# Router logits in the mix phase: transposed two-half accumulation, PSUM evacuation and a summing matmul, with the matching reordering on the vector and tensor engines

A Trainium2 kernel in raw Bass, reviewed for correctness before it was run.

## The reference

~~~python
import math
import jax, jax.numpy as jnp
from jax import lax
import numpy as np
D_MODEL = 1024
BATCH = 1
SEQ = 1024
DEPTH = 1
CHUNK = 64
N_META = 16
D_MIX = D_MODEL
D_A = D_MIX // 2
HEAD_A = 64
H_A = D_A // HEAD_A
LORA_W = 64
LORA_A = 64
LORA_G = 128
DECAY_SCALE = math.exp(-0.5)
GN_EPS_A = 64e-5
D_B = D_MIX - D_A
H_B = 4
HEAD_B = D_B // H_B
ROPE_BASE = 10000.0
GN_EPS_B = 1e-5
P_A = 3 * D_A + LORA_W + LORA_A + LORA_G
P_B = 4 * D_B
P_IN = P_A + P_B
N_GROUPS = 4
EXPERTS_PER_GROUP = 8
N_EXPERTS = N_GROUPS * EXPERTS_PER_GROUP
TOP_K = 2
D_EXPERT = 512
MOE_BLOCK = 128
NORM_EPS = 1e-6
kernel_name = 'hybrid_rwkv7_retention_hmoe'
def rmsnorm(x, g):
    xf = x.astype(jnp.float32)
    y = xf * lax.rsqrt(jnp.mean(xf * xf, axis=-1, keepdims=True) + NORM_EPS)
    return (y * g.astype(jnp.float32)).astype(x.dtype)
def head_norm(y, eps):
    mean = jnp.mean(y, axis=-1, keepdims=True)
    var = jnp.mean(jnp.square(y - mean), axis=-1, keepdims=True)
    return (y - mean) * lax.rsqrt(var + eps)
def rwkv7_mix(z, mu, decay_w0, decay_up, iclr_a0, iclr_up, gate_up, k_k, k_a, r_k, ln_w, ln_b):
    zf = z.astype(jnp.float32)
    z_prev = jnp.pad(zf, ((0, 0), (1, 0), (0, 0)))[:, :-1]
    zs = zf + (z_prev - zf) * mu
    offs = [D_A, 2 * D_A, 3 * D_A, 3 * D_A + LORA_W, 3 * D_A + LORA_W + LORA_A]
    r, k, v, w_lo, a_lo, g_lo = jnp.split(zs, offs, axis=-1)
    log_w = -DECAY_SCALE * jax.nn.sigmoid(decay_w0 + jnp.tanh(w_lo) @ decay_up)
    a = jax.nn.sigmoid(iclr_a0 + a_lo @ iclr_up)
    g = jax.nn.sigmoid(g_lo) @ gate_up
    B_, L_, _ = r.shape
    hs = lambda t: t.reshape(B_, L_, H_A, HEAD_A)
    r, k, v, a, log_w = hs(r), hs(k), hs(v), hs(a), hs(log_w)
    kk = k * k_k.reshape(H_A, HEAD_A)
    kk = kk / jnp.maximum(jnp.sqrt(jnp.sum(kk * kk, axis=-1, keepdims=True)), 1e-12)
    k = k * (1.0 + (a - 1.0) * k_a.reshape(H_A, HEAD_A))
    w = jnp.exp(log_w)
    def step(S, inp):
        r_t, w_t, k_t, v_t, kk_t, b_t = inp
        S = (S * w_t[:, :, None, :]
             + jnp.einsum('bhvk,bhk->bhv', S, -kk_t)[..., None] * b_t[:, :, None, :]
             + v_t[..., None] * k_t[:, :, None, :])
        return S, jnp.einsum('bhvk,bhk->bhv', S, r_t)
    xs = tuple(jnp.moveaxis(t, 1, 0) for t in (r, w, k, v, kk, kk * a))
    S0 = jnp.zeros((B_, H_A, HEAD_A, HEAD_A), jnp.float32)
    _, y = lax.scan(step, S0, xs)
    y = jnp.moveaxis(y, 0, 1)
    y = head_norm(y, GN_EPS_A).reshape(B_, L_, D_A) * ln_w + ln_b
    bonus = jnp.sum(r * k * r_k.reshape(H_A, HEAD_A), axis=-1, keepdims=True) * v
    return (y + bonus.reshape(B_, L_, D_A)) * g
def retention_mix(z, gn_w):
    zf = z.astype(jnp.float32)
    q, k, v, g = jnp.split(zf, 4, axis=-1)
    B_, L_, _ = q.shape
    q = q.reshape(B_, L_, H_B, HEAD_B)
    k = k.reshape(B_, L_, H_B, HEAD_B)
    v = v.reshape(B_, L_, H_B, HEAD_B)
    pos = jnp.arange(L_, dtype=jnp.float32)
    inv_freq = ROPE_BASE ** (-jnp.arange(0, HEAD_B, 2, dtype=jnp.float32) / HEAD_B)
    ang = pos[:, None] * inv_freq[None, :]
    cos = jnp.cos(ang)[None, :, None, :]
    sin = jnp.sin(ang)[None, :, None, :]
    def rope(t):
        t1, t2 = jnp.split(t, 2, axis=-1)
        return jnp.concatenate([t1 * cos - t2 * sin, t1 * sin + t2 * cos], axis=-1)
    q = rope(q)
    k = rope(k) * (HEAD_B ** -0.5)
    pad = (-L_) % CHUNK
    n_chunks = (L_ + pad) // CHUNK
    def chunked(t):
        t = jnp.pad(t, ((0, 0), (pad, 0), (0, 0), (0, 0)))
        return t.reshape(B_, n_chunks, CHUNK, H_B, HEAD_B).transpose(1, 0, 3, 2, 4)
    qc, kc, vc = chunked(q), chunked(k), chunked(v)
    log_gamma = jnp.log1p(-jnp.exp2(-5.0 - jnp.arange(H_B, dtype=jnp.float32)))
    idx = jnp.arange(CHUNK)
    rel = idx[:, None] - idx[None, :]
    decay_in = jnp.where(rel >= 0, jnp.exp(log_gamma[:, None, None] * jnp.maximum(rel, 0).astype(jnp.float32)), 0.0)
    q_decay = jnp.exp(log_gamma[:, None] * (idx + 1).astype(jnp.float32))
    k_decay = jnp.exp(log_gamma[:, None] * (CHUNK - 1 - idx).astype(jnp.float32))
    chunk_decay = jnp.exp(log_gamma * CHUNK)
    scores = jnp.einsum('nbhcd,nbhmd->nbhcm', qc, kc) * decay_in
    inner = jnp.einsum('nbhcm,nbhme->nbhce', scores, vc)
    def step(R, inp):
        q_c, k_c, v_c = inp
        cross = jnp.einsum('bhcd,bhde->bhce', q_c, R) * q_decay[None, :, :, None]
        R = R * chunk_decay[None, :, None, None] + jnp.einsum('bhmd,bhme->bhde', k_c * k_decay[None, :, :, None], v_c)
        return R, cross
    R0 = jnp.zeros((B_, H_B, HEAD_B, HEAD_B), jnp.float32)
    _, cross = lax.scan(step, R0, (qc, kc, vc))
    y = (inner + cross).transpose(1, 0, 3, 2, 4).reshape(B_, n_chunks * CHUNK, H_B, HEAD_B)[:, pad:]
    y = head_norm(y, GN_EPS_B).reshape(B_, L_, D_B) * gn_w
    return y * jax.nn.silu(g)
def hier_moe(u, w_rg, b_rg, w_re, b_re, w_gate, w_up, w_down):
    B_, L_, D_ = u.shape
    T = B_ * L_
    uf = u.reshape(T, D_)
    group_prob = jax.nn.softmax((uf @ w_rg).astype(jnp.float32) + b_rg.astype(jnp.float32), axis=-1)
    g_p, g_idx = lax.top_k(group_prob, 1)
    exp_logits = ((uf @ w_re).astype(jnp.float32) + b_re.astype(jnp.float32)).reshape(T, N_GROUPS, EXPERTS_PER_GROUP)
    exp_logits = exp_logits[jnp.arange(T), g_idx[:, 0]]
    e_p, e_idx = lax.top_k(jax.nn.softmax(exp_logits, axis=-1), TOP_K)
    weight = g_p * e_p / jnp.sum(e_p, axis=-1, keepdims=True)
    expert = g_idx * EXPERTS_PER_GROUP + e_idx
    n_assign = T * TOP_K
    e_flat = expert.reshape(-1).astype(jnp.int32)
    w_flat = weight.reshape(-1)
    tok_flat = jnp.repeat(jnp.arange(T, dtype=jnp.int32), TOP_K)
    order = jnp.argsort(e_flat)
    e_s, w_s, tok_s = e_flat[order], w_flat[order], tok_flat[order]
    counts = jnp.zeros((N_EXPERTS,), jnp.int32).at[e_flat].add(1)
    padded = (counts + MOE_BLOCK - 1) // MOE_BLOCK * MOE_BLOCK
    pad_end = jnp.cumsum(padded)
    pad_start = pad_end - padded
    raw_start = jnp.cumsum(counts) - counts
    dest = pad_start[e_s] + jnp.arange(n_assign, dtype=jnp.int32) - raw_start[e_s]
    n_blocks = -(-(n_assign + N_EXPERTS * (MOE_BLOCK - 1)) // MOE_BLOCK)
    n_rows = n_blocks * MOE_BLOCK
    row_tok = jnp.zeros((n_rows,), jnp.int32).at[dest].set(tok_s)
    row_w = jnp.zeros((n_rows,), jnp.float32).at[dest].set(w_s)
    block_expert = jnp.minimum(jnp.searchsorted(pad_end, jnp.arange(n_blocks, dtype=jnp.int32) * MOE_BLOCK, side='right'), N_EXPERTS - 1)
    x_rows = uf[row_tok].reshape(n_blocks, MOE_BLOCK, D_)
    def run_block(args):
        xb, e = args
        hid = jax.nn.silu(xb @ w_gate[e]) * (xb @ w_up[e])
        return hid @ w_down[e]
    y_rows = lax.map(run_block, (x_rows, block_expert)).reshape(n_rows, D_)
    out = jnp.zeros((T, D_), u.dtype).at[row_tok].add(y_rows * row_w[:, None].astype(u.dtype))
    return out.reshape(B_, L_, D_)
def setup_inputs(seed: int = 0) -> dict:
    key = jax.random.key(seed)
    ks = iter(jax.random.split(key, 32))
    f32 = jnp.float32
    nrm = lambda shape, scale: jax.random.normal(next(ks), shape, f32) * scale
    D = D_MODEL
    return {
        'x': nrm((BATCH, SEQ, D), 1.0),
        'meta_tokens': nrm((N_META, D), 1.0),
        'norm_mix': 1.0 + nrm((DEPTH, D), 0.02),
        'w_in': nrm((DEPTH, D, P_IN), D ** -0.5),
        'shift_mu': jax.random.uniform(next(ks), (DEPTH, P_A), f32, 0.1, 0.9),
        'decay_w0': jax.random.uniform(next(ks), (DEPTH, D_A), f32, -3.0, 3.0),
        'decay_up': nrm((DEPTH, LORA_W, D_A), 0.5 * LORA_W ** -0.5),
        'iclr_a0': nrm((DEPTH, D_A), 0.5),
        'iclr_up': nrm((DEPTH, LORA_A, D_A), 0.5 * LORA_A ** -0.5),
        'gate_up': nrm((DEPTH, LORA_G, D_A), LORA_G ** -0.5),
        'k_k': 0.85 + nrm((DEPTH, D_A), 0.05),
        'k_a': 1.0 + nrm((DEPTH, D_A), 0.05),
        'r_k': nrm((DEPTH, D_A), 0.1),
        'ln_w_a': 1.0 + nrm((DEPTH, D_A), 0.02),
        'ln_b_a': nrm((DEPTH, D_A), 0.02),
        'gn_w_b': 1.0 + nrm((DEPTH, D_B), 0.02),
        'w_out': nrm((DEPTH, D_MIX, D), D_MIX ** -0.5),
        'norm_ffn': 1.0 + nrm((DEPTH, D), 0.02),
        'router_group_w': nrm((DEPTH, D, N_GROUPS), D ** -0.5),
        'router_group_b': nrm((DEPTH, N_GROUPS), 0.01),
        'router_expert_w': nrm((DEPTH, D, N_EXPERTS), D ** -0.5),
        'router_expert_b': nrm((DEPTH, N_EXPERTS), 0.01),
        'moe_w_gate': nrm((DEPTH, N_EXPERTS, D, D_EXPERT), D ** -0.5),
        'moe_w_up': nrm((DEPTH, N_EXPERTS, D, D_EXPERT), D ** -0.5),
        'moe_w_down': nrm((DEPTH, N_EXPERTS, D_EXPERT, D), D_EXPERT ** -0.5),
        'norm_final': 1.0 + nrm((D,), 0.02),
    }
def reference(x, meta_tokens, norm_mix, w_in, shift_mu, decay_w0, decay_up, iclr_a0, iclr_up, gate_up,
              k_k, k_a, r_k, ln_w_a, ln_b_a, gn_w_b, w_out, norm_ffn, router_group_w, router_group_b,
              router_expert_w, router_expert_b, moe_w_gate, moe_w_up, moe_w_down, norm_final):
    B_ = x.shape[0]
    meta = jnp.broadcast_to(meta_tokens[None].astype(x.dtype), (B_, N_META, x.shape[-1]))
    h = jnp.concatenate([meta, x], axis=1)
    for i in range(DEPTH):
        u = rmsnorm(h, norm_mix[i])
        z = u @ w_in[i]
        y_a = rwkv7_mix(z[..., :P_A], shift_mu[i], decay_w0[i], decay_up[i], iclr_a0[i], iclr_up[i], gate_up[i],
                        k_k[i], k_a[i], r_k[i], ln_w_a[i], ln_b_a[i])
        y_b = retention_mix(z[..., P_A:], gn_w_b[i])
        mixed = jnp.concatenate([y_a, y_b], axis=-1).astype(h.dtype)
        h = h + mixed @ w_out[i]
        u = rmsnorm(h, norm_ffn[i])
        h = h + hier_moe(u, router_group_w[i], router_group_b[i], router_expert_w[i], router_expert_b[i],
                         moe_w_gate[i], moe_w_up[i], moe_w_down[i])
    return rmsnorm(h, norm_final)[:, N_META:]
_drawn_inputs = setup_inputs
def setup_inputs(seed=0):
    import zlib
    import numpy as np
    out = dict(_drawn_inputs(seed))
    spreads = {}
    factors = {'k_k': 12.132,
     'ln_w_a': 11.381,
     'ln_b_a': 12.337,
     'gn_w_b': 9.553,
     'router_group_b': 19.445,
     'router_expert_b': 21.707,
     'norm_final': 7.85,
     'norm_ffn': 3.857}
    for name, (base, spread) in spreads.items():
        noise = np.random.default_rng([zlib.crc32(name.encode()), seed]).standard_normal(out[name].shape)
        drawn = base * np.exp(spread * noise) if base else spread * noise
        out[name] = __import__('jax').numpy.asarray(drawn.astype(out[name].dtype))
    for name, factor in factors.items():
        out[name] = (out[name] * factor).astype(out[name].dtype)
    return out
~~~

## The kernel before

This version passed the check below.

Parts that the change does not touch are left out, as marked.

~~~python
from contextlib import ExitStack
import math
import numpy as np
import concourse.bass as bass
from concourse import mybir
F32, F32R, I32 = mybir.dt.float32, mybir.dt.float32r, mybir.dt.int32
ACT = mybir.ActivationFunctionType
ALU = mybir.AluOpType
X = mybir.AxisListType.X
P = 128
D = 1024
KD = D // P
SEQ = 1024
N_META = 16
NT = SEQ // P + 1
NTX = SEQ // P
TOK = N_META + SEQ
ROWS = NT * P
C = 64
DA, HA, HEAD_A = 512, 8, 64
DB, HB, HEAD_B = 512, 4, 128
PA, PB = 3 * DA + 256, 4 * DB
PIN = PA + PB
N_GROUPS, PER_GROUP, NE = 4, 8, 32
NR = N_GROUPS + NE
DE = 512
KE = DE // P
DECAY = math.exp(-0.5)
EXTRA = (2 * SEQ - 1) // P
NBLK = NE + EXTRA
SUB = 16
BLOCKS = [("w", 0), ("g", 0)] + [(kind, q) for q in range(4) for kind in "krv"]
BLOCKS += [(kind, p) for qk in "qk" for p in range(2) for kind in (f"{qk}a", f"{qk}b")]
BLOCKS += [("rg", i) for i in range(4)] + [("rv", i) for i in range(4)]
NB = len(BLOCKS)
SHIFTED = 14
RANGES = ((0, 352), (352, 696), (696, TOK))
UNITS = [(n, r) for r in range(3) for n in range(2)] + [(n, r) for n in range(2, NB) for r in range(3)]
UNIT_NO = {u: i for i, u in enumerate(UNITS)}
Z_BANKS = 3
FM_ROWS = ("decay_w0", "iclr_a0", "k_k", "k_a", "r_k", "gn_w_b")
FM_NAMES = ("a", "b", "k", "r", "q", "kr")
TM_NAMES = ("v", "a", "bh", "kh", "kd", "rv", "rg", "gate", "bonus")
TM_META = ("v", "bh", "kh", "kd", "rv")
# ... lines 45 to 50 left out
M_ROWS = {"ld_t": 1, "ld": 2, "ak_t": 3, "inv_1": 4, "inv_2": 5, "inv_3": 6, "inv_4": 7, "inv": 8}
M_PRODUCTS = {"g": 1, "memory": 2, "q": 3, "l2": 4, "l4": 5, "l8": 6, "inv4": 7, "inv8": 8, "w": 9, "state": 10}
M_COPIES = {"memory": 1, "q": 2, "l2": 4, "l4": 6, "l8": 7, "w": 8, "state": 9}
CONST_PARTS = [
# ... lines 55 to 59 left out
ROUTE_PARTS = [
# ... lines 61 to 69 left out
CONST_AT, NCONST = places(CONST_PARTS)
ROUTE_AT, NROUTE = places(ROUTE_PARTS)
# ... lines 72 to 128 left out
FILL = fills()
META_TURNS = [(name, q) for q in range(4) for name in ("bh", "kh", "v")]
META_TURNS += [("kd", p, a) for p in range(2) for a in range(2)] + [("rv", i) for i in range(4)]
META_NO = {name: i for i, name in enumerate(META_TURNS)}
def layer(nc, d, out):
    with ExitStack() as top:
        sems = {}
        def sem(name):
            if name not in sems:
                sems[name] = nc.alloc_semaphore(name=name)
# ... lines 139 to 143 left out
        def tile(stack, name, shape, dt=F32):
            return stack.enter_context(nc.sbuf_tensor(name, shape, dt))
        scr = lambda name, shape, dt=F32: nc.dram_tensor(name, shape, dt, kind="Internal").ap()
# ... lines 147 to 152 left out
        ps = top.enter_context(nc.psum_tensor("ps", [P, 8, 512], F32))
# ... lines 154 to 184 left out
ZEROS_FROM = 4
# ... lines 186 to 188 left out
def project(nc, d, env):
# ... lines 190 to 192 left out
    with ExitStack() as s:
# ... lines 194 to 248 left out
        N_SH = 3 * SHIFTED
        RG_FREE = (("tm_gate_stored", 64), ("tm_bonus_stored", 64), ("tm_rg_stored0", 16), ("tm_rg_stored1", 16))
# ... lines 251 to 267 left out
        with nc.Block() as block:
            @block.sync
            def _(sp):
# ... lines 271 to 293 left out
                sp.dma_start(gain, d["norm_mix"].partition_broadcast(P)).then_inc(sem("gain_loaded"), 16)
                sp.dma_start(ident, d["consts"][:, 0:P]).then_inc(sem("ident_loaded"), 16)
                load_x(2)
                load_w(0)
# ... lines 298 to 309 left out
                for n in range(1, NB):
# ... lines 311 to 315 left out
                    if ZEROS_FROM <= n < ZEROS_FROM + EXTRA:
                        block_at = (NE + n - ZEROS_FROM) * P
                        sp.dma_start(y_dram[block_at:block_at + P, :].rearrange("p (a c) -> p a c", c=2 * P),
                                     zero[:].unsqueeze(1).to_broadcast([P, D // (2 * P), 2 * P])).then_inc(sem("zero_stored"), 16)
                    if (kind == "k" and i > 0) or n == 14:
                        q = i - 1 if kind == "k" else 3
# ... lines 322 to 403 left out
            def _(act):
# ... lines 405 to 471 left out
                def spread_rnorm(q):
# ... lines 473 to 475 left out
                    act.activation(rnx.rearrange("p (t h c) -> p t h c", h=2, c=C),
                                   rn[:, 1:NT, :].unsqueeze(3).to_broadcast([P, NTX, 2, C]), ACT.Copy).then_inc(sem("rnx_ready"), 1)
                def turned(name, dst, stored):
                    i = FILL[(*name, 0)]
# ... lines 480 to 957 left out
            def _(pe):
# ... lines 959 to 1037 left out
                def gate_ups(q):
                    if q == 0:
                        pe.wait_ge(sem("g_ready"), 3)
                    for f in range(2):
# ... lines 1042 to 1045 left out
                        mm.then_inc(sem("filled"), 1)
                def turn_block(name, src, meta=True):
                    for f in range(2):
                        bank = bank_of((*name, f))
# ... lines 1050 to 1137 left out
def mix(nc, d, env):
    sem, tile, ps, ident, cst = (env[k] for k in ("sem", "tile", "ps", "ident", "cst"))
    fm_dram, tm_dram, tm_meta_dram, h2_dram, u2_dram, y_dram, half, logits, decay = (
        env[k] for k in ("fm_dram", "tm_dram", "tm_meta_dram", "h2_dram", "u2_dram", "y_dram", "half", "logits", "decay"))
    hot, e_max, r_of, slot_row, count, route_consts, route_cst = (
        env[k] for k in ("hot", "e_max", "r_of", "slot_row", "count", "route_consts", "route_cst"))
    weights_at, first_raw, first_at, fm1, m_fm = (env[k] for k in ("weights_at", "first_raw", "first_at", "fm1", "m_fm"))
    BIG = 1e30
    with ExitStack() as s:
        def sb(name, *shape, dt=F32):
            if nc.sbuf_base <= first_at < nc.sbuf_base + 4 * math.prod(shape):
                tile(s, "first_features", [P, (first_at - nc.sbuf_base) // 4 + 4 * len(FM_NAMES) * P + 12 * N_META])
            return tile(s, name, [P, *shape], dt)
        assert nc.sbuf_base == weights_at
        tm, m_tm = sb("tm", TM_NAMES.index("gate"), DA), sb("m_tm", len(TM_META), DA)
        l2_t, l4, ak_t, l4_t = (sb(n, DA) for n in ("l2_t", "l4", "ak_t", "l4_t"))
        assert NTX % 2 == 0 and nc.sbuf_base == weights_at + 2 * 4 * KD * DE
        v_even, gate_bonus, r_even = sb("v_even", DA), sb("gate_bonus", 2, DA), sb("r_even", 4, P)
        w_hi = tile(s, "w_out_hi", [P, KD, D], F32R)
        w_lo, w_raw = env["two_names"](s, "w_out_lo", [P, KD, D], F32R, "w_out_raw", [P, KD, D])
        assert nc.sbuf_base <= first_at
        router_w = sb("router_w", KD, NR)
        gain, router_b, ffn_gain = sb("norm_ffn_rows", D), sb("router_b", NR), sb("ffn_gain", KD)
        h_in, h2, u2, h2_t = sb("h_res", D), sb("h2", D), sb("u2", D), sb("h2_t", KD, P)
        a_hi, a_lo, b_hi, b_lo = (sb(n, 4, P, dt=F32R) for n in ("a_hi", "a_lo", "b_hi", "b_lo"))
        ld_t, ld, lo, rb_t, rk_t, l2, inv, y = (sb(n, DA) for n in ("ld_t", "ld", "lo", "rb_t", "rk_t", "l2", "inv", "y"))
        l8, rz_t, q_m, x_m, x_t, x2_t, x_p, scratch = l2, l2, ak_t, ld_t, ld, l4_t, lo, sb("scratch", DA)
        y_sq = ret_sq = crossed = memory_d = scratch
        z0, m_t = sb("z0", 2, DA), sb("m_t", 2, DA // 2)
        w_m = z0
        state, kept = [sb(f"state{i}", DA // 2) for i in range(2)], [sb(f"kept{i}", DA // 2) for i in range(2)]
        s_t, in_s, y_ret = sb("s_t", HB * P), sb("in_s", DB), sb("y_ret", DB)
        memory = [sb(f"memory{i}", DB) for i in range(2)]
        stat = sb("mix_stat", 10, HA)
        both, load = [sb(f"both{i}", NE) for i in range(2)], [sb(f"load{i}", NE) for i in range(2)]
        e_log, pick, top = sb("t_log", NE), sb("t_pick", NE), sb("route_top", 4)
        is_slot, in_slot = [sb(f"is_slot{j}", P) for j in range(2)], [sb(f"in_slot{j}", NE) for j in range(2)]
        slot_sum = sb("slot_sum", NE)
        (m_ld_t, m_ld, m_ak_t, m_l2, m_l2_t, m_l4, m_l4_t, m_l8) = (h2[0:N_META, i * P:(i + 1) * P] for i in range(8))
        m_inv, m_q, m_w = u2[0:N_META, 0:P], u2[0:N_META, P:P + DA], h_in[0:N_META, 0:DA]
# ... lines 1178 to 1192 left out
        def per_head(small, n=HA):
            return small.unsqueeze(2).to_broadcast([P, n, DA // n])
        def parity(ap, c=C):
            return ap.rearrange("p (q a c) -> p a q c", a=2, c=c)
        def bank_pair(b, at=0):
            return ps[:, b:b + 2, at:at + 256].rearrange("p a (q c) -> p a q c", c=C)
        def all_heads(mask):
            return mask.unsqueeze(1).to_broadcast([P, HA, C])
        def all_pairs(mask):
            return mask.unsqueeze(1).unsqueeze(1).to_broadcast([P, 2, 4, C])
        def m_pair(at):
            return ps[0:N_META, 6:8, at:at + 4 * N_META].rearrange("p a (q c) -> p a q c", c=N_META)
        def m_mask(name):
            return cst(name)[0:N_META, :].unsqueeze(1).unsqueeze(1).to_broadcast([N_META, 2, 4, N_META])
        with nc.Block() as block:
            @block.sync
            def _(sp):
# ... lines 1210 to 1250 left out
                sp.dma_start(gain[:], d["norm_ffn"].partition_broadcast(P)).then_inc(sem("router_loaded"), 16)
                sp.dma_start(ffn_gain[:], d["ffn_gain"]).then_inc(sem("router_loaded"), 16)
                sp.dma_start(router_b[:, 0:N_GROUPS], d["router_group_b"].partition_broadcast(P)).then_inc(sem("router_loaded"), 16)
                sp.dma_start(router_b[:, N_GROUPS:NR], d["router_expert_b"].partition_broadcast(P)).then_inc(sem("router_loaded"), 16)
                sp.dma_start(router_w[:, :, 0:N_GROUPS], d["router_group_w"].rearrange("(k p) n -> p k n", p=P)).then_inc(sem("router_loaded"), 16)
                sp.dma_start(router_w[:, :, N_GROUPS:NR], d["router_expert_w"].rearrange("(k p) n -> p k n", p=P)).then_inc(sem("router_loaded"), 16)
                sp.wait_ge(sem("m_copies_ready"), M_COPIES["state"])
                load_h(1)
# ... lines 1259 to 1401 left out
            def _(dve):
# ... lines 1403 to 1465 left out
                def residual(n, c):
                    cols = slice(c * 512, (c + 1) * 512)
                    if c == 0:
                        dve.wait_ge(sem("h_res_loaded"), 16 * n)
                        if n > 1:
                            dve.wait_ge(sem("h2_stored"), 16 * (n - 1))
                    dve.wait_ge(sem(f"proj{c}_done"), n)
                    tt(h2[:, cols], h_in[:, cols], ps[:, 6 + c, :], ALU.add, "h2_ready")
                def h_variance(n):
                    dve.wait_ge(sem("h2_mean_square"), n)
                    dve.tensor_scalar(stat[:, 7, 0:1], stat[:, 7, 2:3], 1e-6, None, ALU.add).then_inc(sem("var_h"), 1)
                def norm(n):
                    dve.wait_ge(sem("h2_ready"), 2 * n)
                    dve.wait_ge(sem("rstd_h"), n)
                    dve.wait_ge(sem("router_loaded"), 16 * 6)
                    dve.scalar_tensor_tensor(u2[:], h2[:], stat[:, 7, 1:2], gain[:], ALU.mult, ALU.mult).then_inc(sem("u2_ready"), 1)
                def scaled_router():
                    dve.wait_ge(sem("router_loaded"), 16 * 6)
                    tt(router_w[:], router_w[:], ffn_gain[:].unsqueeze(2).to_broadcast([P, KD, NR]), ALU.mult, "router_scaled")
                def logits_of(n):
                    dve.wait_ge(sem("router_done"), n)
                    dve.wait_ge(sem("rstd_h"), n)
                    dve.scalar_tensor_tensor(logits[:, n - 1, :], ps[:, 6, 0:NR], stat[:, 7, 1:2], router_b[:], ALU.mult, ALU.add
                                             ).then_inc(sem("logits_ready"), 1)
                route_steps = [0]
                def step(ins):
                    route_steps[0] += 1
                    ins.then_inc(sem("route_step"), 1)
                    dve.wait_ge(sem("route_step"), route_steps[0])
                def first_of_max(dst, best, values, prio, picks):
                    step(dve.tensor_reduce(best, values, X, ALU.max))
                    step(dve.scalar_tensor_tensor(picks, values, best, prio, ALU.is_equal, ALU.mult))
                    step(dve.tensor_reduce(top[:, 0:1], picks, X, ALU.max))
                    step(dve.tensor_scalar(dst, picks, top[:, 0:1], None, ALU.is_equal))
                def choose_group(n):
                    dve.wait_ge(sem("logits_ready"), n)
                    group = pick[:, 0:N_GROUPS]
                    first_of_max(group, top[:, 1:2], logits[:, n - 1, 0:N_GROUPS], route_cst("group_prio"), group)
                    step(dve.tensor_scalar(group, group, BIG, -BIG, ALU.mult, ALU.add))
                    step(dve.tensor_tensor(heads(e_log[:], N_GROUPS), heads(logits[:, n - 1, N_GROUPS:NR], N_GROUPS),
                                           group.unsqueeze(2).to_broadcast([P, N_GROUPS, PER_GROUP]), ALU.add))
                def choose_first(n):
                    first_of_max(hot[:, 0, n - 1, :], e_max[:, 0, n - 1:n], e_log[:], route_cst("expert_prio"), pick[:])
                    step(dve.scalar_tensor_tensor(e_log[:], hot[:, 0, n - 1, :], -3.0 * BIG, e_log[:], ALU.mult, ALU.add))
                def choose_second(n):
                    first_of_max(hot[:, 1, n - 1, :], e_max[:, 1, n - 1:n], e_log[:], route_cst("expert_prio"), pick[:])
                    step(dve.tensor_tensor(both[n % 2][:], hot[:, 0, n - 1, :], hot[:, 1, n - 1, :], ALU.add))
                    dve.tensor_tensor(load[n % 2][:], load[(n - 1) % 2][:], both[n % 2][:], ALU.add).then_inc(sem("chosen"), 1)
                def ranks(n, bank=6):
                    dve.wait_ge(sem("rank_done"), n)
                    for j in range(2):
                        sums = ps[:, bank, 64:64 + NE]
                        if j == 0:
                            step(dve.tensor_tensor(pick[:], hot[:, j, n - 1, :], sums, ALU.mult))
                        else:
                            dve.tensor_tensor(pick[:], hot[:, j, n - 1, :], sums, ALU.mult).then_inc(sem("ranks_read"), 1)
                            dve.wait_ge(sem("ranks_read"), n)
                        step(dve.tensor_reduce(r_of[:, j, n - 1:n], pick[:], X, ALU.add))
                def entries(n):
                    for j in range(2):
# ... lines 1526 to 1591 left out
                def body(t):
# ... lines 1593 to 1661 left out
                    dve.wait_ge(sem("x_t_ready"), t)
                    dve.wait_ge(sem("x2_t_ready"), t)
                    tt(x_p[:], x_t[:], x2_t[:], ALU.add, "x_p1")
                    if t + 1 < NT:
                        scores(t + 1)
                    dve.wait_ge(sem("x_p1"), t)
                    dve.wait_ge(sem("x3_t_done"), t)
                    tt(x_p[:], x_p[:], ps[:, 5, :], ALU.add, "x_p_ready")
                    if t == 1:
                        low_b(1, 7)
                    if t + 1 < NT:
                        memory_decay(t + 1)
                        memory_next(t + 1)
                    dve.wait_ge(sem("z0_a_ready"), t)
                    dve.wait_ge(sem("z0_q_ready"), t)
                    dve.wait_ge(sem("w_done"), t)
                    tt(w_m[:], z0[:], ps[:, 0:2, :], ALU.add, "w_m_ready")
                    if n:
                        logits_of(n)
                    if n >= 3:
                        rows(n - 2)
                    if n >= 2:
                        ranks(n - 1)
                    dve.wait_ge(sem("rz_done"), t)
                    tt(rz_t[:].rearrange("p (q c k) -> p c q k", c=2, k=C), feat(t, "r").rearrange("p (q c k) -> p c q k", c=2, k=C),
                       bank_pair(2), ALU.add, "rz_t_ready")
                    if t == 1:
                        for k in range(4, 8):
                            w_low(k)
                    state_first(t)
                    keep(t, 1)
                    if t + 1 < NT:
                        b_rows(t + 1)
                    if n >= 2:
                        entries(n - 1)
                    state_last(t)
                    y_rows(t)
                dve.wait_ge(sem("consts_loaded"), 16)
                dve.wait_ge(sem("route_consts_loaded"), 16)
                step(dve.memset(load[0][:], 0.0))
                step(dve.memset(slot_sum[:], 0.0))
                for t in range(1, NT):
                    body(t)
                a_mean(NTX)
                a_centre(NTX)
                a_variance(NTX)
                choose_group(NTX - 1)
                a_gate(NTX)
                low_a(NTX)
                choose_first(NTX - 1)
                choose_second(NTX - 1)
                residual(NTX, 0)
                rows(NTX - 2, 0)
                ranks(NTX - 1, 0)
                entries(NTX - 1)
                rows(NTX - 1, 0)
                residual(NTX, 1)
                h_variance(NTX)
                norm(NTX)
                logits_of(NTX)
                choose_group(NTX)
                choose_first(NTX)
                choose_second(NTX)
                ranks(NTX, 0)
                entries(NTX)
                rows(NTX, 0)
                dve.tensor_copy(slot_row[:, 0:NE], slot_sum[:]).then_inc(sem("slot_row_ready"), 1)
                dve.tensor_copy(count[:], ps[:, 0, 192:192 + NE]).then_inc(sem("slot_row_ready"), 1)
                dve.wait_ge(sem("slot_row_ready"), 2)
            @block.tensor
            def _(pe):
                def turn4(bank, src):
                    for j in range(4):
                        tr = pe.transpose(ps[:, bank, j * P:(j + 1) * P], src[:, j * P:(j + 1) * P], ident)
                    return tr
                def chunks(bank, pairs):
                    for h in range(HA):
                        for c in range(2):
                            p_ = slice(c * C, (c + 1) * C)
                            f = slice(h * C, (h + 1) * C)
                            for n, (lhs, rhs) in enumerate(pairs):
                                mm = pe.matmul(ps[p_, bank, f], lhs[p_, f], rhs[p_, f],
                                               start=(n == 0), stop=(n == len(pairs) - 1))
                    return mm
                QUARTERS = ((0, 0), (1, 1), (0, 1), (1, 0))
                def cross(banks, at_, lhs, rhs):
                    for q in range(4):
                        for a, c in QUARTERS:
                            f = slice(q * P + c * C, q * P + (c + 1) * C)
                            mm = pe.matmul(ps[c * C:(c + 1) * C, banks + a, at_ + q * C:at_ + (q + 1) * C],
                                           lhs[a * C:(a + 1) * C, f], rhs[a * C:(a + 1) * C, f], start=True, stop=True)
                    return mm
                def to_features(banks, pairs, ends=True):
                    for q in range(4):
                        for n, (lhs, rhs) in enumerate(pairs):
                            for c, a in QUARTERS:
                                h = 2 * q + a
                                p_ = slice(c * C, (c + 1) * C)
                                f = slice(h * C, (h + 1) * C)
                                mm = pe.matmul(ps[a * C:(a + 1) * C, banks + c, q * C:(q + 1) * C], lhs[p_, f], rhs[p_, f],
                                               start=(n == 0 and (ends or q == 0)), stop=(ends and n == len(pairs) - 1))
# ... lines 1763 to 1817 left out
                def m_state():
                    pe.wait_ge(sem("m_copies_ready"), M_COPIES["w"])
                    for h in range(HA):
                        a, q, f = h % 2, h // 2, slice(h * C, (h + 1) * C)
                        out_ = ps[a * C:(a + 1) * C, 7, q * C:(q + 1) * C]
                        pe.matmul(out_, m_toks("bh")[:, f], m_w[:, f], start=True, stop=False)
                        mm = pe.matmul(out_, m_toks("kh")[:, f], m_toks("v")[:, f], start=False, stop=True)
                    mm.then_inc(sem("m_products_done"), 1)
                def project(c, hi, lo, at_, first, last):
                    cols = slice(c * 512, (c + 1) * 512)
                    for k_ in range(4):
                        for i, (rows, w) in enumerate(((hi, w_hi), (lo, w_hi), (hi, w_lo))):
                            mm = pe.matmul(ps[:, 6 + c, :], rows[:, k_, :], w[:, at_ + k_, cols],
                                           start=(first and k_ == 0 and i == 0), stop=(last and k_ == 3 and i == 2))
                    return mm
                def ret_rows_0(n):
# ... lines 1834 to 1839 left out
                    pe.wait_ge(sem("b_lo_ready"), n)
                    project(0, b_hi, b_lo, 4, True, False)
                def turn_y(n):
                    pe.wait_ge(sem("mixed_a_ready"), n)
# ... lines 1844 to 1846 left out
                def rwkv_rows_0(n):
                    if n == 1:
                        pe.wait_ge(sem("w_out_lo_ready_a"), 4)
                    pe.wait_ge(sem("a_hi_ready"), n)
                    pe.wait_ge(sem("a_lo_ready"), n)
                    project(0, a_hi, a_lo, 0, False, True).then_inc(sem("proj0_done"), 1)
                def ret_rows_1(n):
                    project(1, b_hi, b_lo, 4, True, False)
                def rwkv_rows_1(n):
                    project(1, a_hi, a_lo, 0, False, True).then_inc(sem("proj1_done"), 1)
                def turn_h2(n):
                    pe.wait_ge(sem("h2_ready"), 2 * n)
                    turn4(6, h2[:, 0:512]).then_inc(sem("h2_turned0"), 1)
                    turn4(7, h2[:, 512:D]).then_inc(sem("h2_turned1"), 1)
                def route(n):
                    pe.wait_ge(sem("router_scaled"), 1)
                    pe.wait_ge(sem("h2_t0_ready"), n)
                    pe.wait_ge(sem("h2_t1_ready"), n)
                    for k_ in range(KD):
                        mm = pe.matmul(ps[:, 6, 0:NR], h2_t[:, k_, :], router_w[:, k_, :], start=(k_ == 0), stop=(k_ == KD - 1))
                    mm.then_inc(sem("router_done"), 1)
                def rank(n, bank=6):
                    pe.wait_ge(sem("chosen"), n)
                    if n == NTX:
                        pe.matmul(ps[:, bank, 192:192 + NE], route_cst("ones"), load[n % 2][:], start=True, stop=True)
                    pe.matmul(ps[:, bank, 64:64 + NE], route_cst("before"), both[n % 2][:], start=True, stop=False)
                    pe.matmul(ps[:, bank, 64:64 + NE], route_cst("ones"), load[(n - 1) % 2][:], start=False, stop=True).then_inc(sem("rank_done"), 1)
                def rows_of(n, bank=6):
                    pe.wait_ge(sem("entries_ready"), 4 * n)
                    for j in range(2):
                        mm = pe.matmul(ps[:, bank, 128:128 + NE], is_slot[j][:], in_slot[j][:], start=(j == 0), stop=(j == 1))
                    mm.then_inc(sem("rows_done"), 1)
                def ret_scores(t):
                    pe.wait_ge(sem("fm_q_loaded"), 16 * t)
                    q_t, kr_t = feat(t, "q"), feat(t, "kr")
                    for h in range(HB):
                        f = slice(h * P, (h + 1) * P)
                        mm = pe.matmul(ps[:, 3, f], kr_t[:, f], q_t[:, f], start=True, stop=True)
                    mm.then_inc(sem("scores_done"), 1)
                def ret_keys(t):
                    pe.wait_ge(sem("tm_kd_loaded"), 16 * t)
                    pe.wait_ge(sem("tm_rv_loaded"), 16 * t)
                    for h in range(HB):
                        f = slice(h * P, (h + 1) * P)
                        mm = pe.matmul(ps[:, 4, f], toks(t, "kd")[:, f], toks(t, "rv")[:, f], start=True, stop=True)
                    mm.then_inc(sem("kv_done"), 1)
                def ret_inner(t):
                    pe.wait_ge(sem("s_t_ready"), t)
                    for h in range(HB):
                        f = slice(h * P, (h + 1) * P)
                        mm = pe.matmul(ps[:, 7, f], s_t[:, f], toks(t, "rv")[:, f], start=True, stop=True)
                    mm.then_inc(sem("inner_done"), 1)
                def ret_cross(t):
# ... lines 1900 to 1903 left out
                    for h in range(HB):
                        f = slice(h * P, (h + 1) * P)
                        mm = pe.matmul(ps[:, 6, f], feat(t, "q")[:, f], memory[(t - 1) % 2][:, f], start=True, stop=True)
                    mm.then_inc(sem("cross_done"), 1)
                def turn_ret(t, bank):
                    pe.wait_ge(sem("mixed_b_ready"), t)
                    turn4(bank, y_ret).then_inc(sem("y_ret_turned"), 1)
                def body(t):
# ... lines 1912 to 2017 left out
                    chunks(0, [(x_p, z0[:, 0, :])])
                    chunks(1, [(x_p, z0[:, 1, :])]).then_inc(sem("w_done"), 1)
                    if n:
                        pe.wait_ge(sem("h2_t0_ready"), n)
                        if n >= 3:
                            rows_of(n - 2)
                        if n >= 2:
                            rank(n - 1)
                        route(n)
                    else:
                        pe.wait_ge(sem("b_lo_ready"), 1)
                    if t + 1 < NT:
                        ret_inner(t + 1)
                        pe.wait_ge(sem("memory_ready"), t + 1)
                    pe.wait_ge(sem("w_m_ready"), t)
                    pe.wait_ge(sem("tm_bh_loaded"), 16 * t)
                    to_features(0, [(wa, b_h)]).then_inc(sem("m_t_done"), 1)
                    to_features(2, [(wa, rb_t)]).then_inc(sem("rz_done"), 1)
                    to_features(4, [(b_h, wq), (k_h, v)], ends=False).then_inc(sem("n_m_done"), 1)
                    if n:
                        pe.wait_ge(sem("logits_ready"), n)
                    if n >= 2:
                        pe.wait_ge(sem("ranks_read"), n - 1)
                    if t + 1 < NT:
                        ret_cross(t + 1)
                    pe.wait_ge(sem("m_t_ready"), t)
                    pe.wait_ge(sem("n_m_done"), t)
                    if n:
                        pe.wait_ge(sem("state0_ready"), n)
                    advance(4, m_t[:, 0, :], state[0]).then_inc(sem("s1_done"), 1)
                    if t + 1 < NT:
                        pe.wait_ge(sem("in_s_ready"), t + 1)
                    chunks(7, [(rk_t, v), (rb_t, wq)]).then_inc(sem("y0_done"), 1)
                    pe.wait_ge(sem("state1_ready"), t)
                    pe.wait_ge(sem("rz_t_ready"), t)
                    advance(5, m_t[:, 1, :], state[1])
                    for q in range(4):
                        for a, c in QUARTERS:
                            p_ = slice(a * C, (a + 1) * C)
                            mm = pe.matmul(ps[c * C:(c + 1) * C, 2 + a, 256 + q * C:256 + (q + 1) * C],
                                           rz_t[p_, q * P + c * C:q * P + (c + 1) * C],
                                           state[c][p_, q * C:(q + 1) * C], start=True, stop=True)
                    mm.then_inc(sem("y1_done"), 1)
                pe.wait_ge(sem("consts_loaded"), 16)
                for t in range(1, NT):
                    body(t)
                ret_rows_0(NTX)
                turn_y(NTX)
                rwkv_rows_0(NTX)
                rank(NTX - 1, 0)
                rows_of(NTX - 2, 0)
                ret_rows_1(NTX)
                rows_of(NTX - 1, 0)
                rwkv_rows_1(NTX)
                turn_h2(NTX)
                route(NTX)
                rank(NTX, 0)
                rows_of(NTX, 0)
def dispatch_and_experts(nc, d, out, env):
    sem, tile, ps, ident = (env[k] for k in ("sem", "tile", "ps", "ident"))
    two_names, cst = env["two_names"], env["route_cst"]
    h2_dram, u2_dram, y_dram, half, logits = (env[k] for k in ("h2_dram", "u2_dram", "y_dram", "half", "logits"))
    hot, e_max, r_of, slot_row, count = (env[k] for k in ("hot", "e_max", "r_of", "slot_row", "count"))
    NTR = NT - 1
    with ExitStack() as outer:
        slots, weight, extra, rows_at = (env[k] for k in ("slots", "weight", "extra", "weights_at"))
        assert nc.sbuf_base == rows_at
        first_lo = [tile(outer, f"{n}_lo0", [P, KD, DE], F32R) for n in ("gate", "up")]
        (gate_lo, gate_raw), (up_lo, up_raw) = (
            zip((first_lo[i], env["first_raw"][i]), two_names(outer, f"{n}_lo1", [P, KD, DE], F32R, f"{n}_raw1", [P, KD, DE]))
            for i, n in enumerate(("gate", "up")))
        down_lo, down_raw = zip(*(two_names(outer, f"down_lo{b}", [P, KE, D], F32R, f"down_raw{b}", [P, KE, D]) for b in range(2)))
        wg_v = d["moe_w_gate"]
        wu_v = d["moe_w_up"]
        wd_v = d["moe_w_down"]
        def one(view, e):
            return (view[e:e + 1] if isinstance(e, int) else view[bass.ds(e, 1)]).rearrange("a p k n -> p (a k) n")
        with ExitStack() as s:
            def sb(name, *shape):
                return tile(s, name, [P, *shape])
            h_at = -(-nc.sbuf_base // 32) * 32
            gate_hi, up_hi = tile(s, "gate_hi", [P, KD, DE], F32R), tile(s, "up_hi", [P, KD, DE], F32R)
            down_hi = tile(s, "down_hi", [P, KE, D], F32R)
            assert NTR * D <= 2 * KD * DE and KE * D <= KD * DE
            h_in = nc.alloc_sbuf_tensor_at("h_last", [P, NTR, D], F32, offset=rows_at)
            y_lower = nc.alloc_sbuf_tensor_at("y_lower", [P, NTR, D], F32, offset=rows_at + 8 * KD * DE)
            y_upper = nc.alloc_sbuf_tensor_at("y_upper", [P, NTR, D], F32, offset=h_at + 4 * KD * DE)
            down_hi_last = nc.alloc_sbuf_tensor_at("down_hi_last", [P, KE, D], F32R, offset=h_at)
            matrices = {"gate": (gate_raw, gate_lo, gate_hi, 6), "up": (up_raw, up_lo, up_hi, 6),
                        "down": (down_raw, down_lo, down_hi, 3)}
            x_rows = [sb(f"x_rows{b}", D) for b in range(2)]
            x_hi, x_lo = (tile(s, n, [P, KD, P], F32R) for n in ("x_hi", "x_lo"))
            hid_hi, hid_lo = (tile(s, n, [P, KE, P], F32R) for n in ("hid_hi", "hid_lo"))
            act_t, hid = sb("act_t", DE), sb("hid", DE)
# ... lines 2112 to 2144 left out
            with nc.Block() as block:
# ... lines 2146 to 2194 left out
                def _(pool):
# ... lines 2196 to 2248 left out
                    AHEAD = 6
# ... lines 2250 to 2340 left out
                def _(dve):
# ... lines 2342 to 2378 left out
                    left_steps = [0]
                    def step(ins):
                        left_steps[0] += 1
                        ins.then_inc(sem("left_step"), 1)
# ... lines 2383 to 2519 left out
                def _(pe):
                    def turn_x(e, b):
# ... lines 2522 to 2526 left out
                        mm.then_inc(sem("x_turned"), 1)
                    def product(bank, a_hi, a_lo, hi, lo, ks, cols=slice(None)):
                        for k in range(ks):
                            for i, (a, w) in enumerate(((a_hi, hi), (a_hi, lo), (a_lo, hi))):
# ... lines 2531 to 2533 left out
                    def gate(e, b):
# ... lines 2535 to 2538 left out
                        if not is_first(e):
                            pe.wait_ge(sem("hid_half"), e)
                        product(0, x_hi, x_lo, gate_hi, gate_lo[b], KD).then_inc(sem("gate_done"), 1)
                    def up(e, b):
                        pe.wait_ge(sem("up_hi_ready"), e + 1)
                        pe.wait_ge(sem("up_lo_ready"), e + 1)
                        if not is_first(e):
                            pe.wait_ge(sem("hid_ready"), e)
                        product(1, x_hi, x_lo, up_hi, up_lo[b], KD).then_inc(sem("up_done"), 1)
                    def turn_hid(e):
                        pe.wait_ge(sem("hid_ready"), e + 1)
# ... lines 2550 to 2552 left out
                    def last_down(e, b):
                        for name in ("hid_hi", "hid_lo", "down_hi", "down_lo", "down_lo2"):
                            pe.wait_ge(sem(f"{name}_ready"), e + 1)
                        product(0, x_hi, x_lo, down_hi_last, down_lo[b], KE, slice(0, 512)).then_inc(sem("last_half_done"), 1)
                        product(1, x_hi, x_lo, down_hi_last, down_lo[b], KE, slice(512, D)).then_inc(sem("down_done"), 1)
                    def down(e, b, between=None):
                        pe.wait_ge(sem("hid_hi_ready"), e + 1)
# ... lines 2560 to 2565 left out
                        if between:
                            between()
                        product(7, hid_hi, hid_lo, down_hi, down_lo[b], KE, slice(512, D)).then_inc(sem("down_done"), 1)
                    def extra_rows():
                        pe.wait_ge(sem("extra_entries_ready"), 1)
# ... lines 2571 to 2600 left out
_NAMES = ['x', 'meta_tokens', 'norm_mix', 'w_in', 'shift_mu', 'decay_w0', 'decay_up', 'iclr_a0', 'iclr_up', 'gate_up',
          'k_k', 'k_a', 'r_k', 'ln_w_a', 'ln_b_a', 'gn_w_b', 'w_out', 'norm_ffn', 'router_group_w', 'router_group_b',
          'router_expert_w', 'router_expert_b', 'moe_w_gate', 'moe_w_up', 'moe_w_down', 'norm_final']
def kernel(**inputs):
# ... lines 2605 to 2627 left out
    for name, a in arrays.items():
        data[name] = nc.dram_tensor("in_" + name, a.shape, mybir.dt.from_np(a.dtype), kind="ExternalInput").ap()
    out = nc.dram_tensor("out_rows", (SEQ, D), F32, kind="ExternalOutput").ap()
# ... lines 2631 to 2634 left out
~~~

## The change

The router product is turned round so that the small, zero-padded router matrix is the stationary operand and `h2_t` streams. Even and odd slices of the model dimension accumulate in the two 64-column halves of the array, into partitions 0-63 and 64-127 of PSUM bank 6. The vector engine copies the two partial sums to `logit_parts`. A single matmul against `add_parts`, two stacked identities, then adds the halves and turns the result back to token rows. That matmul is placed after the `rz` products so that the copy is hidden behind tensor-engine work.

~~~diff
--- before.py
+++ after.py
@@ -1155,9 +1155,9 @@
         v_even, gate_bonus, r_even = sb("v_even", DA), sb("gate_bonus", 2, DA), sb("r_even", 4, P)
         w_hi = tile(s, "w_out_hi", [P, KD, D], F32R)
         w_lo, w_raw = env["two_names"](s, "w_out_lo", [P, KD, D], F32R, "w_out_raw", [P, KD, D])
         assert nc.sbuf_base <= first_at
-        router_w = sb("router_w", KD, NR)
+        router_w, logit_parts, add_parts = sb("router_w", KD, C), sb("logit_parts", P), sb("add_parts", NR)
         gain, router_b, ffn_gain = sb("norm_ffn_rows", D), sb("router_b", NR), sb("ffn_gain", KD)
         h_in, h2, u2, h2_t = sb("h_res", D), sb("h2", D), sb("u2", D), sb("h2_t", KD, P)
         a_hi, a_lo, b_hi, b_lo = (sb(n, 4, P, dt=F32R) for n in ("a_hi", "a_lo", "b_hi", "b_lo"))
         ld_t, ld, lo, rb_t, rk_t, l2, inv, y = (sb(n, DA) for n in ("ld_t", "ld", "lo", "rb_t", "rk_t", "l2", "inv", "y"))
@@ -1480,9 +1480,12 @@
                     dve.wait_ge(sem("router_loaded"), 16 * 6)
                     dve.scalar_tensor_tensor(u2[:], h2[:], stat[:, 7, 1:2], gain[:], ALU.mult, ALU.mult).then_inc(sem("u2_ready"), 1)
                 def scaled_router():
                     dve.wait_ge(sem("router_loaded"), 16 * 6)
-                    tt(router_w[:], router_w[:], ffn_gain[:].unsqueeze(2).to_broadcast([P, KD, NR]), ALU.mult, "router_scaled")
+                    tt(router_w[:, :, 0:NR], router_w[:, :, 0:NR], ffn_gain[:].unsqueeze(2).to_broadcast([P, KD, NR]), ALU.mult, "router_scaled")
+                def logit_rows(n):
+                    dve.wait_ge(sem("router_parts_done"), n)
+                    dve.tensor_copy(logit_parts[:], ps[:, 6, 256:256 + P]).then_inc(sem("logit_parts_ready"), 1)
                 def logits_of(n):
                     dve.wait_ge(sem("router_done"), n)
                     dve.wait_ge(sem("rstd_h"), n)
                     dve.scalar_tensor_tensor(logits[:, n - 1, :], ps[:, 6, 0:NR], stat[:, 7, 1:2], router_b[:], ALU.mult, ALU.add
@@ -1676,16 +1679,18 @@
                     dve.wait_ge(sem("z0_q_ready"), t)
                     dve.wait_ge(sem("w_done"), t)
                     tt(w_m[:], z0[:], ps[:, 0:2, :], ALU.add, "w_m_ready")
                     if n:
-                        logits_of(n)
+                        logit_rows(n)
                     if n >= 3:
                         rows(n - 2)
                     if n >= 2:
                         ranks(n - 1)
                     dve.wait_ge(sem("rz_done"), t)
                     tt(rz_t[:].rearrange("p (q c k) -> p c q k", c=2, k=C), feat(t, "r").rearrange("p (q c k) -> p c q k", c=2, k=C),
                        bank_pair(2), ALU.add, "rz_t_ready")
+                    if n:
+                        logits_of(n)
                     if t == 1:
                         for k in range(4, 8):
                             w_low(k)
                     state_first(t)
@@ -1698,8 +1703,10 @@
                     y_rows(t)
                 dve.wait_ge(sem("consts_loaded"), 16)
                 dve.wait_ge(sem("route_consts_loaded"), 16)
                 step(dve.memset(load[0][:], 0.0))
+                step(dve.memset(router_w[:, :, NR:], 0.0))
+                step(dve.tensor_tensor(add_parts[:], ident[:, 0:NR], ident[:, C:C + NR], ALU.add))
                 step(dve.memset(slot_sum[:], 0.0))
                 for t in range(1, NT):
                     body(t)
                 a_mean(NTX)
@@ -1717,8 +1724,9 @@
                 rows(NTX - 1, 0)
                 residual(NTX, 1)
                 h_variance(NTX)
                 norm(NTX)
+                logit_rows(NTX)
                 logits_of(NTX)
                 choose_group(NTX)
                 choose_first(NTX)
                 choose_second(NTX)
@@ -1862,10 +1870,14 @@
                     pe.wait_ge(sem("router_scaled"), 1)
                     pe.wait_ge(sem("h2_t0_ready"), n)
                     pe.wait_ge(sem("h2_t1_ready"), n)
                     for k_ in range(KD):
-                        mm = pe.matmul(ps[:, 6, 0:NR], h2_t[:, k_, :], router_w[:, k_, :], start=(k_ == 0), stop=(k_ == KD - 1))
-                    mm.then_inc(sem("router_done"), 1)
+                        part = slice(k_ % 2 * C, (k_ % 2 + 1) * C)
+                        mm = pe.matmul(ps[part, 6, 256:256 + P], router_w[:, k_, :], h2_t[:, k_, :], start=(k_ < 2), stop=(k_ >= KD - 2))
+                    mm.then_inc(sem("router_parts_done"), 1)
+                def route_sum(n):
+                    pe.wait_ge(sem("logit_parts_ready"), n)
+                    pe.matmul(ps[:, 6, 0:NR], logit_parts[:], add_parts[:], start=True, stop=True).then_inc(sem("router_done"), 1)
                 def rank(n, bank=6):
                     pe.wait_ge(sem("chosen"), n)
                     if n == NTX:
                         pe.matmul(ps[:, bank, 192:192 + NE], route_cst("ones"), load[n % 2][:], start=True, stop=True)
@@ -2032,8 +2044,10 @@
                     pe.wait_ge(sem("w_m_ready"), t)
                     pe.wait_ge(sem("tm_bh_loaded"), 16 * t)
                     to_features(0, [(wa, b_h)]).then_inc(sem("m_t_done"), 1)
                     to_features(2, [(wa, rb_t)]).then_inc(sem("rz_done"), 1)
+                    if n:
+                        route_sum(n)
                     to_features(4, [(b_h, wq), (k_h, v)], ends=False).then_inc(sem("n_m_done"), 1)
                     if n:
                         pe.wait_ge(sem("logits_ready"), n)
                     if n >= 2:
@@ -2070,8 +2084,9 @@
                 rows_of(NTX - 1, 0)
                 rwkv_rows_1(NTX)
                 turn_h2(NTX)
                 route(NTX)
+                route_sum(NTX)
                 rank(NTX, 0)
                 rows_of(NTX, 0)
 def dispatch_and_experts(nc, d, out, env):
     sem, tile, ps, ident = (env[k] for k in ("sem", "tile", "ps", "ident"))
~~~

## The check

The check is the build for the chip, then a run in the instruction-level simulator with its race detector on. The run must end, and the outputs must be finite and agree with the reference within bounds. The ways it can end:

A. it passes
B. a data race: two accesses to the same memory (SBUF, PSUM or DRAM) that nothing orders, a PSUM bank conflict among them
C. a semaphore race: a wait that different increments can meet, or an increment or clear that is not ordered with a wait and can change what the wait sees
D. deadlock or hang: instructions wait on each other for ever, whether the build finds the cycle, the simulator stops, or the run times out
E. NaN or inf turns up in an output or on the way
F. wrong values: finite, but they differ from the reference by more than the check allows
G. a read of memory that was never written or still holds another tile's data, or an access out of bounds
H. the build refuses the kernel: no space, an operand or instruction that the hardware rules do not allow, or a check of the builder such as low-precision accumulation
I. the chip stops the program with an error

## The review, before the run

**PSUM bank 6 in the steady loop (least trusted).** Its columns are 0:36 for logits, 64:96 for ranks, 128:160 for rows and 256:384 for the new parts. They are disjoint in bytes but lie in one bank over all four quadrants.

Before the change, the tensor engine issued `rows_of(n - 2)`, `rank(n - 1)` and `route(n)`, then left bank 6 alone. It returned only at `ret_cross(t + 1)`, behind waits for `logits_ready` and `ranks_read`. The vector engine read the routing results in bank 6 only after `router_done`, the last of those writes. So no access of one engine to bank 6 was unordered with one of the other.

Now the vector engine runs `logit_rows(n)`, `rows(n - 2)`, `ranks(n - 1)`, then waits for `rz_done`. The tensor engine runs `to_features(0…)`, `to_features(2…)` and `route_sum(n)`. The only wait in `route_sum` is `pe.wait_ge(sem("logit_parts_ready"), n)`, and that semaphore is raised by the copy ahead of `rows` and `ranks`.

- At t = 3 (n = 2, taking n = t - 1), `ranks(1)` reads `ps[:, 6, 64:96]` twice after the copy, while `route_sum(2)` may write `ps[:, 6, 0:36]`. From n = 3 the PSUM read in `rows(n - 2)` joins it.
- The earlier wait on `w_m_ready` does not help, because `w_m` precedes `logit_rows`.
- `rz_done` orders PE before DVE, but `rows` and `ranks` come before that wait.
- `pe.wait_ge(sem("ranks_read"), n - 1)` still stands after `to_features(4…)`, too late for `route_sum`.

Nothing orders this pair. The Trainium skill's "PSUM — Partial Sum Buffer" page says a TensorE write and a VectorE read of one bank and quadrant collide even at disjoint columns. The 32 small fp32 matmuls before `route_sum` probably outlast the few short vector ops, so the values may well be right. That is timing, not ordering.

**Written-bits.** `start=(k_ < 2)` opens one group on partitions 0-63 and one on 64-127. These are different quadrants, so the second start does not clear the first group. Slices 2..7 accumulate, three more on each half. `to_features` already interleaves halves this way. The start in `route_sum` clears bits only, with no group open in bank 6. Safe.

**Layout and numerics.** Stationary [128, 64] against moving [128, 128] gives [64, 128] per half. `add_parts` has a one at rows j and 64 + j of column j, so the sum is the full logit. The result is token-major as `logits_of` expects, and only the fp32 addition order changes. Safe.

**Uninitialised reads.** `memset(router_w[:, :, NR:], 0.0)` covers the padding and the two DMAs cover 0:36. All 128 partitions of 256:384 are written before the copy. Safe.

**Setup ordering.** The memset and the `add_parts` sum go through `step`. The tensor engine sees them through `router_scaled` and `logit_parts_ready`. Safe.

**Counts.** `router_parts_done`, `logit_parts_ready` and `router_done` each rise once per n: seven times in the loop and once in the tail, against waits for n = 1..8. Safe.

**Deadlock.** `rz_done` precedes `route_sum` on PE and `logit_rows` precedes the `rz_done` wait on DVE. `router_done` precedes the `logits_ready` wait. There is no cycle.

**Reuse.** `logit_parts` is rewritten only after `logits_of(n)` waited for `router_done`. `ret_cross` overwrites bank 6 only after `logits_ready`, which follows the copy. Safe.

**Tail.** `rows` and `ranks` use bank 0 there, so `route_sum(NTX)` meets no other reader of bank 6. Safe.

**Space.** `router_w` grows by 896 bytes per partition. The two new tiles add 512 and 144. The fixed-address asserts come before these tiles, and `sb` steps over the `first_at` region. Two semaphores are added. The remaining room cannot be fully counted from the shown lines, so some doubt stays.

Chances: A 20%, B 67%, C 1%, D 2%, E 1%, F 3%, G 1%, H 4%, I 1%.

Forecast: B.

## The result

The version failed with a data race.

~~~text
PsumBankConflict: PSUM bank conflict (core 0): PE WRITE(ps) and the earlier DVE READ(ps) both use PSUM bank 6, partitions 0-31, and nothing orders them: the earlier instruction is DVE instruction #438 and engine PE is only synchronized with DVE instructions through #435. Two engines may not access one 2048-byte PSUM bank within the same 32-partition quadrant at the same time, reads included and whether or not their bytes overlap (here partitions 0-127 on DVE and 0-127 on PE): the bank is one single-ported RAM per partition and the hardware does not arbitrate. On trn2 the NEFF runs to completion and NRT reports TRAINIUM_NC_ERROR_TYPE_PSUM_COLLISION (NRT_EXEC_COMPLETED_WITH_ERR, code 1004), a colliding read can return corrupted data and a colliding Activation or DVE write is mostly dropped; measured for every pairing of a PE write, an Activation read or write and a DVE read or write in one block, clean across quadrants and across banks. Order the two with a semaphore wait, or put them on different banks. (neuron-cc's scheduler fences such pairs, in a pass concourse does not run; Tile serializes the accesses to each PSUM bank.)
Prior Instruction I-5725 : DVE TensorTensor wait:S[route_step]>=22 out=[dt.float32@t_pick_set:[[32, 128], [1, 32]]] in=[dt.float32@hot_set+256:[[512, 128], [1, 32]], dt.float32@ps_set+3136:[[4096, 128], [1, 32]]] op=AluOpType.mult  update:S[ranks_read]++1
Current Instruction I-8620 :  PE Matmult wait:S[logit_parts_ready]>=2 out=[dt.float32@ps_set+3072:[[4096, 128], [1, 36]]] in=[dt.float32@add_parts_set:[[36, 128], [1, 36]], dt.float32@logit_parts_set:[[128, 128], [1, 128]]] start_tensor_calc=True stop_tensor_calc=True tile_size=(128, 128) tile_position=(0, 0)  update:S[router_done]++1
~~~

## The repair

A later version passed the same check. Against the failing version:

~~~diff
--- before.py
+++ after.py
@@ -2039,18 +2039,20 @@
                     else:
                         pe.wait_ge(sem("b_lo_ready"), 1)
                     if t + 1 < NT:
                         ret_inner(t + 1)
                         pe.wait_ge(sem("memory_ready"), t + 1)
                     pe.wait_ge(sem("w_m_ready"), t)
                     pe.wait_ge(sem("tm_bh_loaded"), 16 * t)
                     to_features(0, [(wa, b_h)]).then_inc(sem("m_t_done"), 1)
                     to_features(2, [(wa, rb_t)]).then_inc(sem("rz_done"), 1)
+                    if n >= 2:
+                        pe.wait_ge(sem("ranks_read"), n - 1)
                     if n:
                         route_sum(n)
                     to_features(4, [(b_h, wq), (k_h, v)], ends=False).then_inc(sem("n_m_done"), 1)
                     if n:
                         pe.wait_ge(sem("logits_ready"), n)
                     if n >= 2:
                         pe.wait_ge(sem("ranks_read"), n - 1)
                     if t + 1 < NT:
                         ret_cross(t + 1)
~~~

## Why

**The fault.** The change puts a new PSUM write, `route_sum(n)`, in front of a wait that used to protect bank 6. `pe.matmul(ps[:, 6, 0:NR], logit_parts[:], add_parts[:], ...)` is issued after `to_features(2, ...)` and before `to_features(4, ...)`. Its own wait is `pe.wait_ge(sem("logit_parts_ready"), n)`. `pe.wait_ge(sem("ranks_read"), n - 1)` still stands after `to_features(4, ...)`.

On the vector engine, `logit_rows(n)` raises `logit_parts_ready`. Only then do `rows(n - 2)` (from n = 3) and `ranks(n - 1)` follow, and `ranks` reads `ps[:, bank, 64:64 + NE]` in bank 6 twice. The semaphore that releases the tensor engine is therefore raised ahead of these reads and says nothing about them. `rz_done` orders the tensor engine before the vector engine, and the vector engine waits for it after `ranks`, so it does not help.

**The message, decoded.**
- The PE write is at `ps_set+3072` = 6 × 512, bank 6 column 0, 36 columns wide, waiting for `logit_parts_ready` >= 2. That is `route_sum(2)`.
- The DVE read is at `ps_set+3136`, which is bank 6 column 64. It reads `hot_set+256` from a row of 512 elements. With 2 × 8 × 32 elements that is j = 1, n - 1 = 0, and it raises `ranks_read`. That is the second product of `ranks(1)`, called in the trip with n = 2.
- Its wait on `route_step` >= 22 agrees. Four setup steps, 6 + 5 + 5 from the three choose functions, and two from j = 0 of `ranks` make 22.
- If waits are folded into instructions, the copy is #435, the j = 0 product #436, the reduction #437 and the named product #438. That fits "only synchronized with DVE instructions through #435". This numbering is an inference from the message.

The j = 0 product is uncovered by the same argument, although the message names only the later read. Columns 0:36 and 64:96 are disjoint, but the rule goes by bank and quadrant, so the layout gives no protection.

**Why the earlier version passed.** There, all tensor-engine writes of the routing group in bank 6 came before `router_done`, and the vector engine's reads of the routing results there came after it. The next tensor-engine write there, `ret_cross(t + 1)`, came after both `logits_ready` and `ranks_read`.

**The repair.** The only added lines are `if n >= 2:` and `pe.wait_ge(sem("ranks_read"), n - 1)` in front of `route_sum(n)`. In the trip with n, `ranks(n - 1)` brings `ranks_read` to n - 1, and the increment sits on its last PSUM read. The copy, the reads of `rows(n - 2)` and the j = 0 product come earlier in the vector engine's program, so the wait puts them all before the write. For n = 1 no `ranks` is called, and the copy is covered by `logit_parts_ready`.

No cycle arises. `ranks(n - 1)` needs `rank_done`, which the tensor engine raises before `to_features`, and it stands ahead of the vector engine's wait for `rz_done`. This is a real ordering, not a silenced check. The old wait after `to_features(4, ...)` is now redundant and does no work. The repaired version passed the check.

**Not settled.** The run stopped at this first conflict, so the later trips of the failing version were not seen. Whether the two accesses would overlap in time is not shown, nor is the time the added wait costs.

## On a chip

It can do harm: the Trainium skill's page "PSUM — Partial Sum Buffer" reports that a TensorE write overlapping a VectorE read of one bank and quadrant raises `PSUM_COLLISION`, even at disjoint columns, and that colliding readers mostly get wrong data, with fewer wrong elements for smaller reads. Here the read feeds the ranks, so a wrong value in a chosen expert's column could misplace tokens. Whether the 32 matmuls ahead of `route_sum` always outlast the vector work is not shown, so a clean run on a chip would rest on timing alone.

## The review in hindsight

The review was right in letter and in place. The deciding step was to ask what `logit_parts_ready` covers: "that semaphore is raised by the copy ahead of `rows` and `ranks`". From this it named `ranks(1)` against `route_sum(2)`, the very pair that the tool printed.

It also checked the other candidates for an ordering and rejected each for a stated reason: `w_m_ready` comes too early, `rz_done` points the other way, and the `ranks_read` wait is "too late for `route_sum`". That last remark already contains the repair, since the wait only had to move ahead of the write.

Disjoint columns were not accepted as safety, and the likely timing was kept apart from ordering. The result shows no real flaw in it.

## What to carry to other kernels

When a PSUM write is moved or added earlier in one engine's program, list every access of the other engines to that bank and quadrants, whatever the columns, and find for each the wait that puts it before or after the write. Of its own engine's work, an increment covers at most what that engine issued up to it, not the reads that follow in the same stretch of code. An existing wait on the right semaphore protects nothing that now stands in front of it.
